# A change to a kernel

A Trainium2 kernel in raw Bass. Each change is traced through the code before it is run; then its result is given, and at the end why.

## The inputs

From the reference program:

~~~python
D_MODEL = 1024
BATCH = 1
SEQ = 2048
DEPTH = 1
CTX_LEN = 256
GRID_W = 64
SSD_HEADS = 8
SSD_HEAD_DIM = 64
SSD_WIDTH = SSD_HEADS * SSD_HEAD_DIM
SSD_GROUPS = 2
SSD_STATE = 64
SSD_CONV = 5
SSD_CHUNK = 128
SSD_XBC = SSD_WIDTH + 2 * SSD_GROUPS * SSD_STATE
DT_MIN = 0.001
DT_MAX = 0.1
GLA_HEADS = 4
GLA_KEY_DIM = 64
GLA_VAL_DIM = 128
GLA_QK = GLA_HEADS * GLA_KEY_DIM
GLA_WIDTH = GLA_HEADS * GLA_VAL_DIM
GLA_GATE_RANK = 16
GLA_GATE_NORM = 16.0
GLA_CHUNK = 64
MIX_WIDTH = SSD_WIDTH + GLA_WIDTH
IN_DIM = SSD_WIDTH + SSD_XBC + SSD_HEADS + 2 * GLA_QK + 2 * GLA_WIDTH + GLA_GATE_RANK
N_EXPERTS = 32
N_EXPERT_GROUPS = 8
EXPERTS_PER_GROUP = N_EXPERTS // N_EXPERT_GROUPS
TOP_K = 2
EXPERT_FF = 512
MOE_BLOCK = 128
NORM_EPS = 1e-6
kernel_name = 'hybrid_ssd_gla_moe_prefix_dit'
~~~

The reference program's inputs, by name, type and shape:

~~~text
x: float32 [1, 2048, 1024]
c: float32 [1, 1024]
ctx: float32 [1, 256, 1024]
c_ctx: float32 [1024]
w_mod: float32 [1, 1024, 6144]
b_mod: float32 [1, 6144]
norm1_g: float32 [1, 1024]
norm2_g: float32 [1, 1024]
w_in: float32 [1, 1024, 2840]
conv_w: float32 [1, 5, 768]
conv_b: float32 [1, 768]
dt_bias_f: float32 [1, 8]
dt_bias_b: float32 [1, 8]
a_log_f: float32 [1, 8]
a_log_b: float32 [1, 8]
d_skip: float32 [1, 8]
ssd_norm_g: float32 [1, 512]
gk_up_f: float32 [1, 16, 256]
gk_bias_f: float32 [1, 256]
gk_up_b: float32 [1, 16, 256]
gk_bias_b: float32 [1, 256]
gla_norm_g: float32 [1, 128]
w_out: float32 [1, 1024, 1024]
w_router: float32 [1024, 32]
router_bias: float32 [32]
w_gate: float32 [1, 32, 1024, 512]
w_up: float32 [1, 32, 1024, 512]
w_down: float32 [1, 32, 512, 1024]
final_norm_g: float32 [1024]
~~~

## The kernel

This version passes the check below. Parts that the changes do not touch are left out, as marked.

~~~python
from contextlib import ExitStack
import concourse.bass as bass
from concourse import mybir
ALU = mybir.AluOpType
ACT = mybir.ActivationFunctionType
F32 = mybir.dt.float32
I32 = mybir.dt.int32
AX = mybir.AxisListType.X
P = 128
D = 1024
KT = D // P
SEQ = 2048
CTX = 256
GRP = 256
# ... lines 15 to 17 left out
LT = SEQ // P
SH, SP_, SN = 8, 64, 64
SW = SH * SP_
# ... lines 21 to 34 left out
NE, NG, EG = 32, 8, 4
# ... lines 36 to 48 left out
T_B, T_K, T_X = 0, 2 * SN, 2 * SN + GQK
T_V = T_X + SW
T_DT = T_V + GW
T_GF = T_DT + 2 * SH
T_LEN = T_GF + 2 * GQK
# ... lines 54 to 74 left out
def build(nc, A, out, debug=()):
# ... lines 76 to 89 left out
    with ExitStack() as top:
        def keep(name, shape, dt=F32):
            return top.enter_context(nc.sbuf_tensor(name, shape, dt))
        C = {n: keep(n, [P, P]) for n in ("ident", "ones", "gt", "lt", "gt_bd", "lt_bd")}
# ... lines 94 to 100 left out
        route = {
# ... lines 102 to 110 left out
        K = {"rec": [recs[:, T_LEN * b:T_LEN * (b + 1)] for b in range(3)], "qk": placed(spans, "right", "qk", 2, [P, 4, 4, P]),
# ... lines 112 to 159 left out
def constants(nc, A, C, slab, rows, loaded, small):
    w_d = A["w_mod"].rearrange("l (k p) (n c) -> l n p k c", p=P, c=MW)[0]
    with ExitStack() as ctx:
        sem = Names(nc, ctx, "cst")
# ... lines 164 to 183 left out
        def _(pool):
            n = 0
            for name in ("ident", "le_bd", "ge_bd", "gt_bd", "lt_bd"):
                pool.memset(C[name][:, :], 1.0 if name != "ident" else 0.0).then_inc(made, 1)
# ... lines 188 to 213 left out
        mm = pe.matmul(acc[32 * j:32 * j + 32, :], cond[:, k, :], slab[:, k - ks[0], :], start=(k < 4), stop=(k >= 4))
# ... lines 215 to 217 left out
        mm = pe.matmul(turn[:, m, :], line[:, m * P:(m + 1) * P], sel[:, :], start=True, stop=True)
    return mm
def modulation(nc, A, C, cond, sel, slab, rows, loaded, small, xg, x_loaded, w_in_sb, w_small, w_in_loaded):
    mod = C["mod"]
    with ExitStack() as ctx:
        sem = Names(nc, ctx, "mod")
# ... lines 224 to 248 left out
        def _(pe):
            pe.wait_ge(small, 16 * 9)
            pe.transpose(rows_t[:, :], rows[:, :], C["ident"][0:N_ROWS, 0:N_ROWS]).then_inc(turned, 1)
# ... lines 252 to 264 left out
            dve.tensor_reduce(sel[:, :], C["ident"][:, :].rearrange("p (j c) -> p c j", j=4)[:, 0:2, :], AX, ALU.add)
# ... lines 266 to 281 left out
def projection(nc, A, C, K, xg, x_loaded, w, w_small, w_loaded, cond, sel, tok_rec, feat_rec, ht_rec):
    mod, ident = C["mod"], C["ident"]
# ... lines 284 to 289 left out
    with ExitStack() as ctx:
        sem = Names(nc, ctx, "prj")
# ... lines 292 to 307 left out
        quarters = sb("quarters", [P, GRP])
# ... lines 309 to 324 left out
        small_ps, small_done, dt_ps, dt_done, g_ps, abs_done, exp_done, ln_done, min_done, g_done = (
            sem(n) for n in ("small_product", "quarters_copied", "dt_product", "dt_copied", "g_product",
# ... lines 327 to 349 left out
        def _(sp):
# ... lines 351 to 355 left out
            for d, n in enumerate(("f", "b")):
                sp.dma_start(K["nega"][:, SH * d:SH * (d + 1)], A[f"a_log_{n}"].to_broadcast([P, SH])).then_inc(a_loaded, 16)
# ... lines 358 to 361 left out
            def load_w(k):
                for n, o in enumerate((O_Z, O_G)):
                    sp.dma_start(w_raw[k % 3][:, n, :], A["w_in"][0][k * P:(k + 1) * P, o:o + SW]).then_inc(K["w_loaded"][k % 3], 16)
            def body(it, use, buf, is_ctx, after):
# ... lines 366 to 375 left out
                if not is_ctx:
                    for s in range(2):
# ... lines 378 to 380 left out
                        sp.dma_start(tok_g[it][:, s, :], tm[buf][s]).then_inc(stored[buf] if after is not None else K["last_stored"], 16)
# ... lines 382 to 384 left out
                if SPLIT <= it < LAT_GROUPS:
                    sp.wait_ge(K["w_lo_done"], it - SPLIT + 1)
# ... lines 387 to 397 left out
        def _(act):
# ... lines 399 to 412 left out
            def body(it, use, buf, is_ctx, after):
                for n in range(5):
                    act.wait_ge(feat_ps, it * 5 + (n + 1))
                    if n < 3:
                        if n == 0 and not is_ctx:
                            act.wait_ge(conv_done, it)
                        act.activation(u_raw[:, 2 * n:2 * n + 2, :], pf[(n) % 2][:, :, :], ACT.Copy).then_inc(u_done, 1)
# ... lines 420 to 429 left out
                for s in range(2):
# ... lines 431 to 433 left out
                    act.activation((tm_ctx if is_ctx else tm[buf])[s][:, T_V:T_V + GW], pz[s][:, :], ACT.Copy).then_inc(tok_done, 1)
                for s in range(2):
# ... lines 436 to 438 left out
                    if s == 0:
                        act.wait_ge(junk_done, it * 4 + (8 if after is not None else 4))
# ... lines 441 to 446 left out
                if it == 1:
                    act.wait_ge(a_loaded, 32)
                    act.activation(K["nega"][:, :], K["nega"][:, :], ACT.Exp).then_inc(a_exp, 1)
# ... lines 450 to 452 left out
                if SPLIT <= it < LAT_GROUPS:
                    k = it - SPLIT
                    act.wait_ge(K["w_loaded"][k % 3], 32 * (k // 3 + 1))
                    act.activation(w_hi[:, k, :, :], w_raw[k % 3][:, :, :], ACT.Copy).then_inc(K["w_hi_done"], 1)
            steps(act, head, body)
        @block.gpsimd
        def _(pool):
# ... lines 460 to 463 left out
            def head(it, use, buf, is_ctx):
# ... lines 465 to 472 left out
                pool.tensor_scalar(rstd[:, :], rstd[:, :], 1.0 / D, EPS, ALU.mult, ALU.add).then_inc(rstd_done, 1)
# ... lines 474 to 480 left out
        def _(pe):
# ... lines 482 to 497 left out
            def body(it, use, buf, is_ctx, after):
# ... lines 499 to 545 left out
                for s in range(2):
                    pe.matmul(pz[s][:, :], quarters[:, s * P:(s + 1) * P], up[:, :], start=True, stop=True).then_inc(g_ps, 1)
                pe.wait_ge(silu_done, it + 1)
                pe.wait_ge(qk_done, it * 2 + 2)
                for s in range(2):
                    for half in range(2):
# ... lines 552 to 559 left out
                        for j, f in enumerate(tiles):
                            mm = pe.transpose(pt[q % 2][:, j * P:(j + 1) * P], fm[:, f, s * P:(s + 1) * P], ident[:, :])
                        mm.then_inc(back_ps, 1)
                if after is not None:
# ... lines 564 to 567 left out
        def _(dve):
            dve.wait_ge(w_loaded, 16 * KT + 16)
            dve.tensor_copy(w_small[:, :, 0:SH], w[:, :, O_DT - O_XBC:O_DT - O_XBC + SH]).then_inc(wsm_done, 1)
            for d in range(2):
                dve.tensor_reduce(sel_dt[:, SH * d:SH * (d + 1)], ident[:, :].rearrange("p (j c) -> p c j", j=4)[:, 0:SH, :], AX,
# ... lines 573 to 590 left out
            def body(it, use, buf, is_ctx, after):
# ... lines 592 to 613 left out
                dve.tensor_scalar(quarters[:, :], psm[:, 0:GRP], ident[:, ONE:ONE + 1], None, ALU.add).then_inc(small_done, 1)
                if after is not None:
                    head(*after)
                if after is not None:
# ... lines 618 to 650 left out
                if after is not None:
# ... lines 652 to 655 left out
                if it == 1:
                    dve.wait_ge(a_exp, 1)
                    dve.tensor_scalar(K["nega"][:, :], K["nega"][:, :], -1.0, None, ALU.mult).then_inc(a_done, 1)
                if SPLIT <= it < LAT_GROUPS:
                    k = it - SPLIT
                    dve.wait_ge(K["w_hi_done"], k + 1)
                    dve.tensor_tensor(w_lo[:, k, :, :], w_raw[k % 3][:, :, :], w_hi[:, k, :, :].bitcast(F32), ALU.subtract).then_inc(K["w_lo_done"], 1)
# ... lines 663 to 670 left out
def chunks(nc, A, C, K, tok_rec, feat_rec, ht_rec, back_state, fwd_chunk, qk_rec, a_rows, zg_rec, w_gated):
# ... lines 672 to 676 left out
    with ExitStack() as ctx:
        sem = Names(nc, ctx, "chk")
# ... lines 679 to 682 left out
        w_his, w_los, w_raw = ([K[n][0], sb(n, [P, KT - KA, 2, SW], F32R)] for n in ("w_hi", "w_lo")), None, K["w_raw"]
        w_his, w_los = w_his
        nega = K["nega"]
        def half(pair, k):
            return pair[0][:, k, :, :] if k < KA else pair[1][:, k - KA, :, :]
        rec, qk, zg, fc, st = (K[n] for n in ("rec", "qk", "zg", "fc", "st"))
        feat = [sb(f"feat{b}", [P, F_TILES, P]) for b in range(NR)]
        ht = [K["hT"][:, :, P:2 * P], K["hT"][:, :, 0:P]]
        x_hi, x_lo = ([sb(f"{n}{b}", [P, KT, P], F32R) for b in range(2)] for n in ("x_hi", "x_lo"))
        ar = [sb(f"ar{b}", [2 * SH, P]) for b in range(2)]
        ex, kend, xw = sb("ex", [P, 2, GQK]), sb("kend", [P, 2, GQK]), sb("xw", [P, 2, SW])
# ... lines 694 to 697 left out
        gate_bc, wo_raw = sb("gate_bc", [P, D]), sb("wo_raw", [P, SW])
# ... lines 699 to 703 left out
        w_loaded, w_hi_done, w_lo_done, last_stored = (K[n] for n in ("w_loaded", "w_hi_done", "w_lo_done", "last_stored"))
        rec_loaded = [sem(f"rec{b}_loaded") for b in range(NR)]
        ht_loaded = [sem(f"ht{b}_loaded") for b in range(2)]
        fc_stored, ar_stored, qk_stored, zg_stored = ([sem(f"{n}{b}_stored") for b in range(2)] for n in ("fc", "ar", "qk", "zg"))
        st_saved = [sem(f"st{b}_saved") for b in range(3)]
# ... lines 709 to 730 left out
        def _(sp):
            def load_w(k):
                for n, o in enumerate((O_Z, O_G)):
                    sp.dma_start(w_raw[k % NW][:, n, :], A["w_in"][0][k * P:(k + 1) * P, o:o + SW]).then_inc(w_loaded[k % NW], 16)
# ... lines 735 to 738 left out
            def load(i):
                if i > CT:
                    sp.dma_start(rec[i % NR][:, :], tok_rec[at(i)]).then_inc(rec_loaded[i % NR], 16)
# ... lines 742 to 747 left out
            for i in range(TILES):
# ... lines 749 to 762 left out
                if CT <= i < LAST:
# ... lines 764 to 767 left out
                    sp.dma_start(back_state[at(i)], st[i % 3][:, :, :].rearrange("p a b -> p (a b)")).then_inc(st_saved[i % 3], 16)
# ... lines 769 to 783 left out
        def _(pool):
            for j in range(2 * KT):
                k, half = j // 2, slice(SW * (j % 2), SW * (j % 2 + 1))
# ... lines 787 to 793 left out
        def _(act):
            def weights(ks):
                for k in ks:
                    act.wait_ge(w_loaded[k % NW], 32 * (k // NW + 1))
                    act.activation(half(w_his, k), w_raw[k % NW][:, :, :], ACT.Copy).then_inc(w_hi_done, 1)
            def features(i):
# ... lines 800 to 803 left out
                act.activation(x_hi[b][:, :, :], ht[b], ACT.Copy).then_inc(x_hi_done, 1)
            def exponentials(i):
# ... lines 806 to 818 left out
                if i >= CT:
                    act.activation(fc[b][:, FC_A:FC_LEN], small[:, 32:48], ACT.Copy).then_inc(small_read, 1)
# ... lines 821 to 830 left out
            def spread_c(i):
# ... lines 832 to 836 left out
                for g in range(2):
                    op = act.activation(cz[64 * g:64 * g + 64, g, :], f[64 * g:64 * g + 64, 1, :], ACT.Copy)
                op.then_inc(cz_done, 1)
            def rows(i):
# ... lines 841 to 844 left out
                act.activation(ar[b][:, :], small[0:2 * SH, 64:192], ACT.Copy).then_inc(ar_done, 1)
            def forward(i):
                b = i % 2
                act.wait_ge(ends_done, 3 * i + 3)
                act.activation(fc[b][:, FC_DEC:FC_DEC + 4], ends[b][:, 16:20], ACT.Copy).then_inc(fwd_done, 1)
                act.wait_ge(grow_done, i + 1 + latents(i + 1))
                act.activation(fc[b][:, FC_DEC + 4:FC_A].rearrange("p (a c) -> p a c", a=2),
                               grow[b][:, 0:2, :].rearrange("p a (c t) -> p a c t", c=2)[:, :, :, 63], ACT.Copy).then_inc(fwd_done, 1)
                act.wait_ge(next_done, i + 1)
                for n, src in enumerate((wide, early, late)):
                    act.activation(fc[b][:, 256 * n:256 * n + 256], src[:, 0:256], ACT.Copy).then_inc(fwd_done, 1)
            def gated(i):
# ... lines 857 to 859 left out
                for n, done in enumerate((z_ps, g_ps)):
                    act.wait_ge(done, latents(i + 1))
# ... lines 862 to 880 left out
        def _(pe):
            def sums(i):
                r = rec[i % NR]
# ... lines 884 to 900 left out
            def gate_product(i, n, done):
# ... lines 902 to 910 left out
                mm.then_inc(done, 1)
            def scores(i):
                pe.wait_ge(small_read, latents(i + 1))
                pe.transpose(small[0:2 * SH, 64:192], fc[i % 2][:, FC_A:FC_LEN], C["ident"][:, :])
                pe.wait_ge(cz_done, latents(i + 1))
                pe.matmul(small[:, 192:448], feat[i % NR][:, 0, :], cz[:, :, :].rearrange("p g i -> p (g i)"), start=True, stop=True).then_inc(scores_ps, 1)
            def products(i):
                r = rec[i % NR]
# ... lines 919 to 934 left out
            for n, to in enumerate((early, late)):
                for j in range(4):
                    mm = pe.matmul(to[:, P * j:P * (j + 1)], C["mod"][:, 2 * KT + 4 * n + j, 0:1].to_broadcast([P, P]), C["ident"][:, :],
# ... lines 938 to 959 left out
        def _(dve):
            dve.memset(st[0][:, :, :], 0.0).then_inc(zeroed, 1)
# ... lines 962 to 971 left out
            def log_decays(i):
# ... lines 973 to 975 left out
                dve.tensor_tensor(dta[i % 2][:, :], rec[i % NR][:, T_DT:T_DT + 2 * SH], nega[:, :], ALU.mult).then_inc(dta_done, 1)
            def weighted(i):
                r = rec[i % NR]
# ... lines 979 to 988 left out
                dve.tensor_tensor(xw[:, :, :].rearrange("p d (h c) -> p d h c", h=SH),
                                  r[:, T_X:T_X + SW].rearrange("p (h c) -> p h c", h=SH).unsqueeze(1).to_broadcast([P, 2, SH, SP_]),
# ... lines 991 to 1006 left out
            def timed_scores(i):
                r, n = rec[i % NR], latents(i)
# ... lines 1009 to 1017 left out
            def states(i):
                now, nxt, e, w = st[i % 3], st[(i + 1) % 3], ends[i % 2], grow[i % 2]
# ... lines 1020 to 1040 left out
            def out_weight(j):
                k, half = j // 2, slice(SW * (j % 2), SW * (j % 2 + 1))
                dve.wait_ge(gate_done, 2)
                dve.wait_ge(wo_loaded, 16 * j + 16)
                gain = C["cols"][:, R_SG + k:R_SG + k + 1] if k < SW // P else C["cols"][:, R_GG:R_GG + 1]
# ... lines 1046 to 1070 left out
def mixer(nc, A, C, K, route, tok_rec, feat_rec, back_state, fwd_chunk, qk_rec, a_rows, zg_rec, w_gated, x_mid, h_rows):
    mod, ident = C["mod"], C["ident"]
# ... lines 1073 to 1076 left out
    with ExitStack() as ctx:
        sem = Names(nc, ctx, "mix")
# ... lines 1079 to 1082 left out
        rec = [K["rec"][b][:, T_X:T_GF] for b in (2, 1)]
        zg, qks, fch = ([K[n][b] for b in (1, 0)] for n in ("zg", "qk", "fc"))
        bst = [K["st"][b] for b in (2, 1)]
        cT = [sb(f"cT{b}", [P, P]) for b in range(2)]
        st = [sb(f"st{b}", [P, 3, 256]) for b in range(2)]
        abc = sb("abc", [P, 2, SH, P])
# ... lines 1089 to 1094 stand in the diff
        junk, xD = K["rec"][0][:, 0:D], K["rec"][0][:, D:D + SW]
        am, both = sb("am", [P, 2, 4, P]), sb("both", [P, 2, 2, P])
        m = sb("m", [P, D])
        m_hi, m_lo = sb("m_hi", [P, KT, P], F32R), sb("m_lo", [P, KT, P], F32R)
        x1 = [sb(f"x1{b}", [P, D]) for b in range(2)]
        xs, xsT = sb("xs", [P, D]), sb("xsT", [P, KT, P])
        ssm, ssx = sb("ssm", [P, 8]), sb("ssx", [P, 1])
        rs, rsx = sb("rs", [P, 8]), sb("rsx", [P, 1])
        py, po, at, tr = ps("py"), ps("po"), ps("at"), ps("tr")
        mhalf, eps_done, eps_added = sb("mhalf", [P, 4]), sem("mhalf_set"), sem("eps_added")
        shift_bc = sb("shift_bc", [P, D])
        w_raw = [x1[0][:, :], x1[1][:, :], xs[:, :], xsT[:, :, :].rearrange("p k c -> p (k c)")]
        NW = len(w_raw)
        ctx_fc = [junk, m]
        front_loaded, rec_loaded, x_loaded, zg_loaded = ([sem(f"{n}{b}_loaded") for b in range(2)] for n in ("front", "rec", "x", "zg"))
# ... lines 1110 to 1119 left out
        y_ps, at_ps, am_done, both_done, o_ps = (
            sem(n) for n in ("y_product", "attn_product", "attn_masked", "attn_summed", "o_product"))
        y_sum, y_gated, y_sq, y_rs, y_done = (sem(n) for n in ("y_sum", "y_gated", "y_square", "y_rstd", "y_normed"))
        o_sq, o_rs, o_normed, o_done = (sem(n) for n in ("o_square", "o_rstd", "o_normed", "o_gated"))
# ... lines 1124 to 1130 stand in the diff
        @block.sync
        def _(sp):
            for t in range(CT):
                sp.dma_start(ctx_fc[t][:, 0:FC_A], fwd_chunk[t][:, 0:FC_A]).then_inc(ctx_loaded, 16)
            sp.dma_start(skip[:, :], A["d_skip"].to_broadcast([P, SH])).then_inc(setup, 16)
            sp.dma_start(w_rt[:, :, :], A["w_router"].rearrange("(k p) e -> p k e", p=P)).then_inc(setup, 16)
# ... lines 1137 to 1144 left out
            def load(t):
# ... lines 1146 to 1154 left out
                sp.dma_start(rec[b], tok_rec[t + CT][:, T_X:T_GF]).then_inc(rec_loaded[b], 16)
# ... lines 1156 to 1187 left out
        def _(pool):
# ... lines 1189 to 1192 left out
            def skipped(t):
# ... lines 1194 to 1197 left out
                pool.tensor_tensor(xD[:, :].rearrange("p (h c) -> p h c", h=SH), rec[t % 2][:, 0:SW].rearrange("p (h c) -> p h c", h=SH),
                                   skip[:, :].unsqueeze(2).to_broadcast([P, SH, SP_]), ALU.mult).then_inc(skip_done, 1)
            eps = [0]
            def rstd(to, of, w, square, done, n):
# ... lines 1202 to 1205 left out
                pool.tensor_tensor(to, to, mhalf[:, 0:w], ALU.pow).then_inc(done, 1)
            skipped(0)
            for n in range(LT + 1):
                now, before, _ = tiles(n)
                if now is not None:
# ... lines 1211 to 1219 left out
                if before is not None:
# ... lines 1221 to 1228 left out
        def _(act):
            def split_m(t, n):
                act.wait_ge(mt_ps, 2 * t + n + 1)
                act.activation(m_hi[:, 4 * n:4 * n + 4, :], tr[:, n, :].rearrange("p (a b) -> p a b", a=4), ACT.Copy).then_inc(hi_done, 1)
            def decays(t, g):
                act.wait_ge(seg_done, 2 * t + g + 1)
                act.activation(E[:, 4 * g:4 * g + 4, :], E[:, 4 * g:4 * g + 4, :], ACT.Exp).then_inc(seg_exp, 1)
            def inter_decays(t):
                act.wait_ge(cs_loaded, 64 * t + 64)
# ... lines 1238 to 1247 stand in the diff
                    act.wait_ge(y_rs, t)
                    act.wait_ge(o_sq, 4 * t)
                if t >= 2:
                    act.wait_ge(x_sq, t - 1)
                act.activation(junk[:, 0:SW], m[:, 0:SW], ACT.Square, scale=SW ** -0.5, accum_out=ssm[:, 4:5]).then_inc(y_sq, 1)
            def normed_y(t):
                act.wait_ge(y_rs, t + 1)
                act.activation(m[:, 0:SW], m[:, 0:SW], ACT.Copy, scale=rs[:, 4:5]).then_inc(y_done, 1)
            def squares_x(t):
# ... lines 1257 to 1261 left out
                act.activation(junk[:, :], x1[t % 2][:, :], ACT.Square, scale=D ** -0.5, accum_out=ssx[:, :]).then_inc(x_sq, 1)
            def squares_o(t):
# ... lines 1264 to 1267 left out
                for h in range(GH):
                    act.activation(junk[:, GV * h:GV * (h + 1)], po[:, h % 2, P * (h // 2):P * (h // 2 + 1)], ACT.Square, scale=GV ** -0.5,
# ... lines 1270 to 1274 left out
            def weights(ks):
                for k in ks:
                    act.wait_ge(w_loaded[k % NW], 16 * (k // NW + 1))
                    act.activation(w_hi[:, k, :], w_raw[k % NW], ACT.Copy).then_inc(w_hi_done, 1)
# ... lines 1279 to 1286 left out
            for n in range(LT + 2):
                now, before, done = tiles(n)
                if before is not None:
# ... lines 1290 to 1293 left out
                if now is not None:
# ... lines 1295 to 1297 left out
                if done is not None:
                    turned_x(done)
                if now is not None:
                    if now + 1 < LT:
# ... lines 1302 to 1307 stand in the diff
        @block.tensor
        def _(pe):
            for n, part in enumerate((4, 3)):
                if n:
                    pe.wait_ge(spread_done, 2 * n)
                for j in range(KT):
                    mm = pe.matmul(tr[:, j // 4, P * (j % 4):P * (j % 4 + 1)], mod[:, part * KT + j, 0:1].to_broadcast([P, P]), ident[:, :],
# ... lines 1315 to 1317 left out
            for k in range(KT):
                mm = pe.matmul(po[:, 0, 0:NE], mod[:, 3 * KT + k, 0:1].to_broadcast([P, P]), w_rt[:, k, :], start=(k == 0), stop=(k == KT - 1))
# ... lines 1320 to 1322 left out
            def turned_m(t, n):
# ... lines 1324 to 1326 left out
                for j in range(4):
                    mm = pe.transpose(tr[:, n, P * j:P * (j + 1)], m[:, P * (4 * n + j):P * (4 * n + j + 1)], ident[:, :])
                mm.then_inc(mt_ps, 1)
            def turned_x(t):
                pe.wait_ge(xs_done, t + 1)
                pe.wait_ge(am_done, min(2 * (t + 2) + 2, 2 * LT))
                for n in range(2):
                    for j in range(4):
                        mm = pe.transpose(at[:, n, P * j:P * (j + 1)], xs[:, P * (4 * n + j):P * (4 * n + j + 1)], ident[:, :])
                    mm.then_inc(xt_ps, 1)
# ... lines 1337 to 1345 left out
                            mm = pe.matmul(tr[:, n, :], a[:, k, :], w[:, k, 512 * n:512 * (n + 1)], start=(k == 0 and i == 0),
                                           stop=(k == KT - 1 and i == 2))
                            if k == KT - 1 and i == 2:
                                mm.then_inc(op_ps, 1)
# ... lines 1350 to 1360 stand in the diff
                if t >= 2:
                    pe.wait_ge(rec_loaded[t % 2], 32 * (t // 2))
                if t:
                    pe.wait_ge(y_sum, t)
                for h in range(SH):
                    pe.matmul(py[:, h // 4, 64 * (h % 4):64 * (h % 4) + 64], M[:, h, :], rec[t % 2][:, 64 * h:64 * h + 64],
# ... lines 1367 to 1377 left out
            def attn(t):
# ... lines 1379 to 1382 left out
                if t >= 3:
                    pe.wait_ge(xt_done, 2 * (t - 3) + 2)
# ... lines 1385 to 1389 left out
            def gla(t):
                r, qd = rec[t % 2], qks[t % 2][:, 0, :, :]
# ... lines 1392 to 1398 left out
                if t >= 3:
                    pe.wait_ge(log_done, t - 2)
                for pair in range(2):
                    for hh in range(2):
                        h = 2 * pair + hh
                        pe.matmul(po[:, hh, P * pair:P * (pair + 1)], both[:, hh, pair, :], r[:, M_V + GV * h:M_V + GV * (h + 1)],
                                  start=True, stop=False, skip_group_check=True)
                    for d, s_in in enumerate((st[t % 2], bst[t % 2])):
                        for c in range(2):
                            for hh in range(2):
                                mm = pe.matmul(po[64 * c:64 * c + 64, hh, P * pair:P * (pair + 1)],
                                               qd[64 * hh:64 * hh + 64, 2 * d + pair, 64 * c:64 * c + 64],
                                               s_in[64 * hh:64 * hh + 64, 1 + c, P * pair:P * (pair + 1)],
                                               start=False, stop=(d == 1), skip_group_check=True)
                mm.then_inc(o_ps, 1)
            for n in range(LT + 2):
# ... lines 1415 to 1420 stand in the diff
                    turned_m(before, 1)
                if now is not None:
                    gla(now)
                if done is not None:
                    turned_x(done)
                if before is not None:
# ... lines 1427 to 1432 stand in the diff
            for b in range(2):
                dve.memset(st[b][:, :, :], 0.0).then_inc(zeroed, 1)
            dve.wait_ge(zeroed, 2)
            def state_mid(i, t):
                f, now = fch[i % 2] if i >= CT else ctx_fc[i], st[i % 2]
# ... lines 1438 to 1444 left out
            def state_next(i, t):
                f, now, nxt = fch[i % 2] if i >= CT else ctx_fc[i], st[i % 2], st[(i + 1) % 2]
                if t is not None and t:
# ... lines 1448 to 1454 left out
                                             in1=f[:, 512 + P * pair:512 + P * (pair + 1)], op0=ALU.mult, op1=ALU.add)
                dve.wait_ge(decayed, i + 1)
                dve.tensor_tensor(nxt[:, 0, :], nxt[:, 0, :], f[:, 0:256], ALU.add).then_inc(next_done, 1)
            dve.wait_ge(ctx_loaded, 16 * CT)
# ... lines 1459 to 1464 stand in the diff
                    dve.tensor_copy(spread[:, 512 * h:512 * h + 512], tr[:, h, :]).then_inc(spread_done, 1)
            dve.wait_ge(shift_ps, 1)
            dve.tensor_copy(rt_shift[:, :], po[:, 0, 0:NE]).then_inc(shift_done, 1)
            dve.wait_ge(spread_done, 4)
# ... lines 1469 to 1501 left out
            def split_m(t, n):
                dve.wait_ge(hi_done, 2 * t + n + 1)
                dve.tensor_tensor(m_lo[:, 4 * n:4 * n + 4, :], tr[:, n, :].rearrange("p (a b) -> p a b", a=4),
# ... lines 1505 to 1511 stand in the diff
                for hh in range(2):
                    dve.wait_ge(at_ps, t + 1)
                    mask = incl_bd[:, :, :].unsqueeze(2).to_broadcast([P, 2, 2, P])
# ... lines 1515 to 1520 left out
            def gated_y(t):
# ... lines 1522 to 1525 left out
                dve.tensor_tensor(m[:, 0:SW].rearrange("p (g c) -> p g c", g=2), py[:, :, 0:256], xD[:, :].rearrange("p (g c) -> p g c", g=2), ALU.add).then_inc(y_sum, 1)
# ... lines 1527 to 1529 left out
                dve.tensor_tensor(m[:, 0:SW], m[:, 0:SW], zg[t % 2][:, 0, :], ALU.mult).then_inc(y_gated, 1)
# ... lines 1531 to 1536 left out
            def scaled_x(t):
                if t:
                    dve.wait_ge(xt_ps, 2 * t)
# ... lines 1540 to 1543 left out
            def gated_o(t):
# ... lines 1545 to 1547 left out
                dve.tensor_tensor(m[:, SW:D].rearrange("p (a b c) -> p b a c", a=2, b=2), po[:, :, 0:256].rearrange("p b (a c) -> p b a c", a=2),
                                  rs[:, 0:4].rearrange("p (a b) -> p b a", b=2).unsqueeze(3).to_broadcast([P, 2, 2, GV]), ALU.mult).then_inc(o_normed, 1)
                dve.wait_ge(o_normed, t + 1)
                dve.tensor_tensor(m[:, SW:D], m[:, SW:D], zg[t % 2][:, 1, :], ALU.mult).then_inc(o_done, 1)
            segment(0, 0)
            segment(0, 1)
            decayed_scores(0)
            decayed_c(0)
            for n in range(LT + 2):
                now, before, done = tiles(n)
# ... lines 1558 to 1563 stand in the diff
                    weights(range(NW))
                if before is not None:
                    split_m(before, 0)
                    split_m(before, 1)
                if n == 1:
                    weights(range(NW, KT))
                if now is not None:
# ... lines 1571 to 1574 left out
                if now is not None:
                    gated_o(now)
                if more:
                    decayed_scores(now + 1)
                    decayed_c(now + 1)
# ... lines 1580 to 1587 stand in the diff
def load_part(sp, A, weights, w_loaded, n, e, place):
    sp.dma_start(weights[n][:, place, :].rearrange("p a (k f) -> p (a k) f", k=FF // P if n == 2 else KT),
                 A[("w_gate", "w_up", "w_down")[n]][0][e].rearrange("(k p) f -> p k f", p=P)).then_inc(w_loaded[n], 16)
def slots(nc, A, C, route, toks, weights, w_loaded, x_mid, h_rows):
    logits, plan = route["logits"], route["plan"]
    with ExitStack() as ctx:
        sem = Names(nc, ctx, "slt")
# ... lines 1595 to 1598 left out
        s, sel, selm, eq = (sb(n, [P, LT, NE]) for n in ("sig", "sel", "selm", "eq"))
        hot = [sb(f"hot{j}", [P, LT, NE]) for j in range(2)]
        both, base = sb("both", [P, LT, NE]), sb("base", [P, LT, NE])
        bias = sb("bias", [P, NE])
# ... lines 1603 to 1605 left out
        down_g, down_e = sb("down_g", [P, NG]), sb("down_e", [P, NE])
        best = sb("best", [P, LT])
        wsum = sb("wsum", [P, LT])
        prior = sb("prior", [P, LT + 1, NE])
        limits = sb("limits", [P, 16])
        over = sb("over", [P, NE, 16])
        nblk, bend, bstart = sb("nblk", [P, NE]), sb("bend", [P, NE]), sb("bstart", [P, NE])
        diag, ncol, lec = sb("diag", [NE, NE]), sb("ncol", [NE, 1]), sb("lec", [NE, NE])
        past = sb("past", [1, TAB, NE])
# ... lines 1615 to 1625 left out
        spare = sb("spare", [P, D])
        excl, tot, pb = ps("excl", [P, LT, NE]), ps("tot", [P, LT, NE]), ps("pb", [P, 512])
# ... lines 1628 to 1634 left out
        def _(sp):
            sp.dma_start(bias[:, :], A["router_bias"].rearrange("(a e) -> a e", a=1).to_broadcast([P, NE])).then_inc(bias_loaded, 16)
# ... lines 1637 to 1642 left out
        def _(act):
            act.activation(s[:, :, :], logits[:, :, :], ACT.Sigmoid).then_inc(sig_done, 1)
        @block.tensor
        def _(pe):
# ... lines 1647 to 1650 left out
            pe.matmul(pb[:, 0:NE], C["ones"][0:NE, :], lec[:, :], start=True, stop=True).then_inc(bend_ps, 1)
# ... lines 1652 to 1658 left out
        def _(pool):
            pool.iota(down_g[:, :], pattern=[[-1, NG]], base=NG, channel_multiplier=0,
                      allow_small_or_imprecise_dtypes=True).then_inc(made, 1)
            pool.iota(down_e[:, :], pattern=[[-1, NE]], base=NE, channel_multiplier=0,
# ... lines 1663 to 1679 left out
        def _(dve):
            done = [0]
            def then(ins):
                done[0] += 1
                ins.then_inc(chain, 1)
                dve.wait_ge(chain, done[0])
            def over_e(x):
                return x.unsqueeze(2).to_broadcast([P, LT, NE])
# ... lines 1688 to 1690 left out
            then(dve.tensor_tensor(sel[:, :, :], s[:, :, :], bias[:, :].unsqueeze(1).to_broadcast([P, LT, NE]), ALU.add))
# ... lines 1692 to 1700 left out
            then(dve.tensor_reduce(best[:, :], gscore[:, :, :], AX, ALU.max))
# ... lines 1702 to 1704 left out
            then(dve.tensor_reduce(best[:, :], geq[:, :, :], AX, ALU.max))
# ... lines 1706 to 1712 left out
            for j in range(2):
                then(dve.tensor_reduce(best[:, :], selm[:, :, :], AX, ALU.max))
                then(dve.tensor_tensor(eq[:, :, :], selm[:, :, :], over_e(best[:, :]), ALU.is_equal))
                then(dve.tensor_tensor(eq[:, :, :], eq[:, :, :], down_e[:, :].unsqueeze(1).to_broadcast([P, LT, NE]), ALU.mult))
                then(dve.tensor_reduce(best[:, :], eq[:, :, :], AX, ALU.max))
# ... lines 1718 to 1722 left out
            for j in range(2):
                then(dve.tensor_tensor(eq[:, :, :], hot[j][:, :, :], s[:, :, :], ALU.mult))
                then(dve.tensor_reduce(route["gate"][:, :, j], eq[:, :, :], AX, ALU.add))
            then(dve.tensor_tensor(wsum[:, :], route["gate"][:, :, 0], route["gate"][:, :, 1], ALU.add))
            then(dve.reciprocal(wsum[:, :], wsum[:, :]))
            then(dve.tensor_tensor(route["gate"][:, :, :], route["gate"][:, :, :], wsum[:, :].unsqueeze(2).to_broadcast([P, LT, 2]), ALU.mult))
# ... lines 1729 to 1732 left out
            then(dve.tensor_tensor(over[:, :, :], prior[:, LT, :].unsqueeze(2).to_broadcast([P, NE, 16]),
                                   limits[:, :].unsqueeze(1).to_broadcast([P, NE, 16]), ALU.is_gt))
            then(dve.tensor_reduce(nblk[:, :], over[:, :, :], AX, ALU.add))
            then(dve.tensor_scalar(nblk[:, :], nblk[:, :], 1.0, None, ALU.max))
            then(dve.tensor_tensor(diag[:, :], nblk[0:NE, :], C["ident"][0:NE, 0:NE], ALU.mult))
            then(dve.tensor_reduce(ncol[:, :], diag[:, :], AX, ALU.add))
            dve.tensor_scalar(lec[:, :], C["le"][0:NE, 0:NE], ncol[:, :], None, ALU.mult).then_inc(lec_done, 1)
            dve.wait_ge(bend_ps, 1)
            then(dve.tensor_copy(bend[:, :], pb[:, 0:NE]))
# ... lines 1742 to 1744 left out
            then(dve.tensor_tensor(base[:, :, :], base[:, :, :], bstart[:, :].unsqueeze(1).to_broadcast([P, LT, NE]), ALU.add))
            for j in range(2):
                then(dve.tensor_tensor(eq[:, :, :], hot[j][:, :, :], base[:, :, :], ALU.mult))
                then(dve.tensor_reduce(slot_f[:, :, j], eq[:, :, :], AX, ALU.add))
            then(dve.tensor_copy(route["slot"][:, :, :], slot_f[:, :, :]))
            then(dve.tensor_scalar(pos_i[:, :, :], route["slot"][:, :, :], P - 1, None, ALU.bitwise_and))
# ... lines 1751 to 1755 left out
            for c in range(4):
# ... lines 1757 to 1763 left out
                for n, of in enumerate((val, route["gate"])):
                    op = dve.tensor_tensor(parts[b][:, :, n, :], in_block[b][:, :, :], of[:, t, j].unsqueeze(2).to_broadcast([P, H, TAB]), ALU.mult)
                op.then_inc(parts_done, 1)
            def by_block(x):
                return x.unsqueeze(2).to_broadcast([1, TAB, NE])
            def by_expert(x):
                return x.unsqueeze(1).to_broadcast([1, TAB, NE])
            then(dve.tensor_scalar(last[:, :], bend[0:1, NE - 1:NE], -1.0, None, ALU.add))
            then(dve.tensor_tensor(blk[:, :], bnum[0:1, :], last[:, :].to_broadcast([1, TAB]), ALU.min))
            then(dve.tensor_tensor(past[:, :, :], by_block(blk[:, :]), by_expert(bend[0:1, :]), ALU.is_ge))
            then(dve.tensor_reduce(eb[:, :], past[:, :, :], AX, ALU.add))
            then(dve.tensor_copy(plan[:, PL_ORDER:PL_ORDER + TAB], eb[:, :]))
            then(dve.tensor_scalar(plan[:, PL_PAR:PL_PAR + TAB], plan[:, PL_ORDER:PL_ORDER + TAB], 1, None, ALU.bitwise_and))
            then(dve.tensor_scalar(more[:, :], eb[:, :], 1.0, float(NE - 1), ALU.add, ALU.min))
# ... lines 1778 to 1780 left out
            then(dve.tensor_scalar(more[:, :], eb[:, :], float(NE - 1), None, ALU.is_lt))
            then(dve.tensor_tensor(due[:, :], due[:, :], more[:, :], ALU.mult))
            then(dve.tensor_copy(plan[:, PL_LOAD:PL_LOAD + TAB], due[:, :]))
            then(dve.tensor_tensor(npf[:, :], bnum[0:1, 0:MAXB].rearrange("p (a b) -> p a b", b=2)[:, :, 0],
                                   bend[0:1, NE - 1:NE].to_broadcast([1, MAXB // 2]), ALU.is_lt))
            then(dve.tensor_reduce(eb[:, 0:1], npf[:, :], AX, ALU.add))
# ... lines 1787 to 1791 left out
def experts(nc, A, C, route, toks, parts, w_loaded, h_rows, x_mid):
    mod, ident, plan = C["mod"], C["ident"], route["plan"]
# ... lines 1794 to 1797 left out
    with ExitStack() as ctx:
        sem = Names(nc, ctx, "exp")
# ... lines 1800 to 1805 left out
        xg = [sb(f"xg{b}", [P, D]) for b in range(2)]
# ... lines 1807 to 1809 left out
        yb = sb("yb", [P, D])
        to = [sb(f"to{b}", [P, 2], I32) for b in range(2)]
        gate_bc = sb("gate_bc", [P, D])
# ... lines 1813 to 1817 left out
        (pool_held, sync_held, act_held, idx_ready, gate_ps, gate_done, hi_done, lo_done, used, xt_ps,
         xhi_done, xlo_done, silu_done, h_done, ht_ps, hhi_done, hlo_done, y_copied, y_free, y_done, stored) = (
            sem(n) for n in ("pool_held", "sync_held", "act_held", "idx_ready", "gate_spread",
                             "gate_done", "w_hi_done", "w_lo_done", "piece_used", "x_transposed", "x_hi_done", "x_lo_done",
# ... lines 1822 to 1834 left out
        def _(sp):
            sp.wait_ge(gate_done, 2)
            def body(r, u):
                b = r * 2 + u
                with sp.If(entry(sp, b, PL_LOAD, 1) > 0):
                    order, par, e = entry(sp, b, PL_ORDER, NE - 1), entry(sp, b, PL_PAR, 1), entry(sp, b, PL_NEXT, NE - 1)
# ... lines 1841 to 1846 left out
        def _(pool):
# ... lines 1848 to 1855 left out
            for b in range(2, 4):
                pool.wait_ge(xt_ps, 2 * b - 2)
# ... lines 1858 to 1861 left out
            def body(r, u):
                b = r * 2 + u
                hold(pool, xt_ps, b * 2 + 6, pool_held)
# ... lines 1865 to 1879 left out
        def _(act):
            act.wait_ge(gate_done, 2)
            def high(s, part, half, place):
                act.activation(w_hi[:, s % 3:s % 3 + 1, :], raw(part, half, place), ACT.Copy).then_inc(hi_done, 1)
            def features(b, u):
                for q in range(2):
                    act.wait_ge(xt_ps, b * 2 + (q + 1))
                    act.activation(x_hi[u][:, 4 * q:4 * q + 4, :], tx[q][:, :].rearrange("p (a b) -> p a b", a=4),
                                   ACT.Copy).then_inc(xhi_done, 1)
# ... lines 1889 to 1898 left out
            order = entry(act, 1, PL_ORDER, NE - 1)
# ... lines 1900 to 1902 left out
            def body(r, u):
                b = r * 2 + u
                pars = [entry(act, b + n, PL_PAR, 1) for n in range(3)]
                orders = [entry(act, b + n, PL_ORDER, NE - 1) for n in range(3)]
# ... lines 1907 to 1915 left out
                act.activation(h_hi[:, :, :], ph[:, :].rearrange("p (k c) -> p k c", k=KF), ACT.Copy).then_inc(hhi_done, 1)
# ... lines 1917 to 1926 left out
        def _(pe):
            for j in range(KT):
                pe.matmul(pd[j // 4][:, P * (j % 4):P * (j % 4 + 1)], mod[:, 5 * KT + j, 0:1].to_broadcast([P, P]), ident[:, :],
                          start=True, stop=True).then_inc(gate_ps, 1)
            pe.wait_ge(gate_done, 2)
            def turn(b, use, u):
                pe.wait_ge(gathered[u], use * 16 + 16)
                for q in range(2):
                    if type(b) is not int or b:
                        pe.wait_ge(xlo_done, b * 2 + (q - 1))
                    for j in range(4):
                        mm = pe.transpose(tx[q][:, P * j:P * (j + 1)], xg[u][:, P * (4 * q + j):P * (4 * q + j + 1)], ident[:, :])
                    mm.then_inc(xt_ps, 1)
# ... lines 1940 to 1954 left out
            def body(r, u):
# ... lines 1956 to 1962 left out
                for j in range(KF):
                    mm = pe.transpose(ph[:, P * j:P * (j + 1)], h[:, P * j:P * (j + 1)], ident[:, :])
# ... lines 1965 to 1969 left out
                for half in range(2):
                    s = 6 + half
                    pe.wait_ge(lo_done, b * 6 + (s + 1 + CREDIT))
                    for k in range(2):
                        for n in range(2):
                            mm = product(s, b, pd[n], h_hi, h_lo, 2 * half + k, D * k + 512 * n, half + k == 0, half + k == 2)
# ... lines 1976 to 2029 left out
def combine(nc, A, x_mid, out):
# ... lines 2031 to 2033 left out
    with ExitStack() as ctx:
        sem = Names(nc, ctx, "cmb")
        def sb(name, shape, dt=F32):
            return ctx.enter_context(nc.sbuf_tensor(f"{name}_c", shape, dt))
        xr = [sb(f"x{b}", [P, D]) for b in range(LT)]
        o = [sb(f"o{b}", [P, D]) for b in range(NB)]
        junk, fg = sb("junk", [P, D]), sb("fg", [P, D])
# ... lines 2041 to 2048 left out
        def _(sp):
            for t in range(LT):
                sp.dma_start(xr[t][:, :], x_mid_t[t]).then_inc(x_loaded[t], 16)
                if t == 1:
                    sp.dma_start(fg[:, :], A["final_norm_g"].rearrange("(a d) -> a d", a=1).to_broadcast([P, D])).then_inc(fg_loaded, 16)
# ... lines 2054 to 2059 left out
        def _(pool):
            pool.memset(mhalf[:, :], -0.5).then_inc(half_done, 1)
            pool.wait_ge(half_done, 1)
            for t in range(LT):
                pool.wait_ge(ss_done, t + 1)
                pool.tensor_scalar(ss[t][:, :], ss[t][:, :], 1.0 / D, EPS, ALU.mult, ALU.add).then_inc(r_step, 1)
# ... lines 2066 to 2086 left out
_OUTS = [((1, SEQ, D), 'float32')]
# ... lines 2088 to 2103 left out
~~~

## The check

Each version is built for the chip and then run in the instruction-level simulator with its race detector on. The run must end, and the outputs must be finite and agree with the reference within bounds. A version can fail by a data race, a semaphore race, a deadlock, NaN or inf, wrong values, a read of memory that it has not written, or a refusal by the build. The simulator fills memory that was never written with NaN and refuses most reads of bytes that still belong to an earlier tile. The race detector takes semaphore waits and drains, with what follows from them, as order. Queue order serves between TensorE's matmuls and transposes, except in the row-tile case below; on another engine it does not order a compute instruction's write after an earlier compute instruction's read, whatever the distance. It also counts as data races, when nothing orders them, two engines on one PSUM bank and 32-partition quadrant, reads included; two matmuls from different row tiles of one tiling mode into one bank and quadrant; and two Pool instructions in which different Q7 cores both read or both write the same 16 partitions, the cores being counted from each operand's start partition. A wait on an engine's compute instruction covers its earlier compute instructions. Most reads of SBUF or PSUM bytes last written under another tensor's name are refused, padding included.

## Change 1, to the kernel above

~~~diff
--- before.py
+++ after.py
@@ -1089,6 +1089,7 @@
         cs = sb("cs", [P, 2, 4, P])
         w_hi, w_lo = sb("w_hi", [P, KT, D], F32R), sb("w_lo", [P, KT, D], F32R)
         w_rt, rt_shift = sb("w_rt", [P, KT, NE]), sb("rt_shift", [P, NE])
+        sum4, quarters = K["st"][0][:, 0, 0:NE], K["rec"][0][:, D + SW:D + SW + P]
         scale_bc, skip = sb("scale_bc", [P, D]), sb("skip", [P, SH])
         E, other = sb("E", [P, SH, P]), sb("other", [P, 4, P])
         M = sb("M", [P, SH, P])
@@ -1124,7 +1125,9 @@
         mt_ps, hi_done, lo_done, op_ps = (sem(n) for n in ("m_transposed", "m_hi_done", "m_lo_done", "out_product"))
         x_added, x_sq, x_rs, xs_done, rows_added = (
             sem(n) for n in ("x_added", "x_square", "x_rstd", "x_scaled", "rows_added"))
-        xt_ps, xt_done, log_ps, log_done = (sem(n) for n in ("x_transposed", "xT_done", "logits_product", "logits_done"))
+        xt_ps, xt_done, quarter_ps, quarter_done, log_ps, log_done = (
+            sem(n) for n in ("x_transposed", "xT_done", "logit_quarters", "quarters_copied", "logits_product", "logits_done"))
+        sum4_done = sem("sum_4_done")
         block = ctx.enter_context(nc.Block())
         def tiles(n):
             return tuple(t if 0 <= t < LT else None for t in (n, n - 1, n - 2))
@@ -1238,10 +1241,15 @@
                 act.activation(cs[:, :, :, :], cs[:, :, :, :], ACT.Exp).then_inc(cs_exp, 1)
             def turned_x(t):
                 if t:
-                    act.wait_ge(log_ps, t)
+                    act.wait_ge(quarter_ps, t)
                 for n in range(2):
                     act.wait_ge(xt_ps, 2 * t + n + 1)
                     act.activation(xsT[:, 4 * n:4 * n + 4, :], at[:, n, :].rearrange("p (a b) -> p a b", a=4), ACT.Copy).then_inc(xt_done, 1)
+            def quartered(t):
+                act.wait_ge(quarter_ps, t + 1)
+                if t:
+                    act.wait_ge(log_ps, t)
+                act.activation(quarters[:, :], po[:, 0, 256:256 + P], ACT.Copy).then_inc(quarter_done, 1)
             def squares_y(t):
                 act.wait_ge(y_gated, t + 1)
                 if t:
@@ -1302,6 +1310,8 @@
                         decays(now + 1, 0)
                         decays(now + 1, 1)
                         inter_decays(now + 1)
+                if done is not None:
+                    quartered(done)
                 if before is not None:
                     squares_x(before)
                     act.dma_start(x_mid_t[before], x1[before % 2][:, :]).then_inc(x1_stored[before % 2], 16)
@@ -1350,11 +1360,14 @@
             def router(t):
                 pe.wait_ge(xt_done, 2 * t + 2)
                 pe.wait_ge(o_normed, min(t + 3, LT))
-                if t:
-                    pe.wait_ge(log_done, t)
                 for k in range(KT):
-                    mm = pe.matmul(po[:, 0, 256:256 + NE], xsT[:, k, :], w_rt[:, k, :], start=(k == 0), stop=(k == KT - 1))
-                mm.then_inc(log_ps, 1)
+                    j = k % 4
+                    mm = pe.matmul(po[32 * j:32 * j + 32, 0, 256:256 + P], w_rt[:, k, :], xsT[:, k, :], start=(k < 4), stop=(k >= 4))
+                mm.then_inc(quarter_ps, 1)
+            def logit_sums(t):
+                pe.wait_ge(quarter_done, t + 1)
+                pe.wait_ge(sum4_done, 1)
+                pe.matmul(po[:, 0, 256 + P:256 + P + NE], quarters[:, :], sum4[:, :], start=True, stop=True).then_inc(log_ps, 1)
             def ssd(t):
                 h_f, h_b = st[t % 2], bst[t % 2]
                 pe.wait_ge(m_ready, 2 * t + 2)
@@ -1415,6 +1428,9 @@
                 now, before, done = tiles(n)
                 if now is not None:
                     attn(now)
+                if n >= 3:
+                    logit_sums(n - 3)
+                if now is not None:
                     ssd(now)
                 if before is not None:
                     turned_m(before, 0)
@@ -1427,6 +1443,7 @@
                     project(before, range(KT))
                 if done is not None:
                     router(done)
+            logit_sums(LT - 1)
         @block.vector
         def _(dve):
             incl_bd = C["incl_bd"]
@@ -1459,6 +1476,7 @@
             for i in range(CT):
                 state_mid(i, None)
                 state_next(i, None)
+            dve.tensor_reduce(sum4[:, :], ident[:, :].rearrange("p (j c) -> p c j", j=4), AX, ALU.add).then_inc(sum4_done, 1)
             for n, spread in enumerate((scale_bc, shift_bc)):
                 dve.wait_ge(spread_ps, n + 1)
                 for h in range(2):
@@ -1505,7 +1523,7 @@
                                   m_hi[:, 4 * n:4 * n + 4, :].bitcast(F32), ALU.subtract).then_inc(lo_done, 1)
             def logits(t):
                 dve.wait_ge(log_ps, t + 1)
-                dve.tensor_tensor(route["logits"][:, t, :], po[:, 0, 256:256 + NE], rt_shift[:, :], ALU.add).then_inc(log_done, 1)
+                dve.tensor_tensor(route["logits"][:, t, :], po[:, 0, 256 + P:256 + P + NE], rt_shift[:, :], ALU.add).then_inc(log_done, 1)
             def masked_attn(t):
                 if t:
                     dve.wait_ge(both_done, t)
@@ -1558,6 +1576,9 @@
                 more = now is not None and now + 1 < LT
                 if now is not None:
                     masked_attn(now)
+                if n >= 3:
+                    logits(n - 3)
+                if now is not None:
                     state_mid(now + CT, now)
                     state_next(now + CT, now)
                 if n == 0:
@@ -1580,8 +1601,7 @@
                 if before is not None:
                     residual(before)
                     scaled_x(before)
-                if done is not None:
-                    logits(done)
+            logits(LT - 1)
 TAB = MAXB + 4
 PL_ORDER, PL_PAR, PL_NEXT, PL_LOAD, PL_PAIRS = 0, TAB, 2 * TAB, 3 * TAB, 4 * TAB
 PL_LEN = PL_PAIRS + 1
~~~

### Trace

1. The hunks, in order.
   - Setup: `sum4` aliases `K["st"][0][:, 0, 0:NE]`, and `quarters` aliases `K["rec"][0][:, D + SW:D + SW + P]`.
   - Semaphores: `quarter_ps`, `quarter_done` and `sum4_done` are added.
   - ScalarE: `turned_x` waits on `quarter_ps` instead of `log_ps`. `quartered(t)` copies `po[:, 0, 256:384]` to `quarters`, and is called late in the step.
   - TensorE: `router` loses its `log_done` wait and writes four column tiles of `po` bank 0. `logit_sums` writes `po[:, 0, 384:416]`, at step t+3 after `attn`, with one last call after the loop.
   - VectorE: `sum4` is built by a reduce. `logits` reads columns 384:416, moves to step t+3 after `masked_attn`, and has one last call after the loop.

2. New aliases. `T_X` = 128 + 256 = 384, `T_V` = 896, `T_DT` = 1408, `T_GF` = 1424, `T_LEN` = 1936. `quarters` takes columns 1536:1664 of record 0. `junk` holds 0:1024 and `xD` holds 1024:1536, so nothing overlaps. The mixer's `rec` uses records 2 and 1, and its `bst` uses `K["st"]` 2 and 1, so record 0's tail and `st[0]` are free. Both are written before being read: `sum4` by the reduce, guarded by `pe.wait_ge(sum4_done, 1)`, and `quarters` by the copy, guarded by `quarter_done`.

3. Shapes and values. `ident` viewed as `p c j` with j=4 is [128, 32, 4]. Reduced over j, `sum4[p, c]` is 1 where p mod 32 = c. `router` uses stationary `w_rt[:, k, :]` (128×32) and moving `xsT[:, k, :]` (128×128), giving [32, 128] at partitions 32j. `logit_sums` uses stationary `quarters` (128×128 tokens) and moving `sum4` (128×32), giving [128 tokens, 32]. It adds the four quarters, so the numbers are right.

4. Accumulation flags. k = 0..3 start quadrants 0..3, and k = 4..7 add with stop. The Trainium skill's PSUM page says a start clears bits over the bank in the written quadrants only, so starting quadrant 1 leaves quadrant 0's open sum alone. All tiles contract over 128 rows, so there are no different row tiles. This is sound.

5. Trip counts. LT = 16 and n runs 0..17. `router(done)` covers t = 0..15 at n = 2..17. `logit_sums(n-3)` covers 0..14, and the last call covers 15. `logits` matches. Does any wait form a cycle? `router(t)` needs `o_normed` t+3 from `gated_o(t+2)` in the same step. `quartered(t)` then needs `quarter_ps`, and the next step's `logit_sums(t)` needs `quarter_done`. On the printed lines no producer sits behind its consumer: `attn` issues before `logit_sums`, and VectorE's `masked_attn` comes before `logits`. The contents of some ScalarE step lines (1290 to 1297) are left out.

6. The `quarters` buffer. Could `quartered(t)` overwrite it while `logit_sums(t-1)` still reads it? `if t: act.wait_ge(log_ps, t)` means logit sum t-1 is complete. Closed. `xsT` is likewise released by `quarter_ps` t, after router t-1's last matmul.

7. Bank 0 of `po`, middle trip n = 8. TensorE issues `logit_sums(5)`, then `gla(8)`, then `router(6)`. VectorE's `logits(5)` reads the bank in between. `gla(8)` holds `if t >= 3: pe.wait_ge(log_done, t - 2)`, that is `log_done` ≥ 6, the increment of `logits(5)`. `router(6)` follows that wait on the same queue, so the removed wait in `router` is replaced by the one in `gla`. ScalarE's `quartered(6)` follows `quarter_ps`, so it is ordered too. The first trip with a logit, n = 3, has `gla(3)` waiting for `log_done` ≥ 1, which is `logits(0)`.

8. n = 16: `now` is None, so there is no `gla`. TensorE issues `logit_sums(13)`, `turned_m(15, …)`, `turned_x(14)`, `project(15, …)`, `router(14)`. Is `logits(13)` done before `router(14)` writes bank 0? `log_done` is not waited on here. However, `project(15)` multiplies `m_lo`, which `split_m(15, …)` writes on VectorE in step 16, after `logits(13)`. The project's wait line is left out, but a `lo_done` wait there would cover the earlier read. On that footing this trip is ordered.

9. n = 17: `now` and `before` are both None, and `done` = 15. TensorE issues only `logit_sums(14)`, `turned_x(15)` and `router(15)`. VectorE's step 17 begins with `logits(14)`, which waits `log_ps` ≥ 15 and reads `po[:, 0, 384:416]`. What orders that read before `router(15)`?
   - `turned_x(15)` waits `xs_done` ≥ 16, from `scaled_x(15)` in VectorE step 16, before `logits(14)`. `am_done` is capped at 32, also older.
   - `router(15)` waits `xt_done` ≥ 32 and `o_normed` ≥ 16. The latter came from `gated_o(15)` in step 15.
   - `xt_done` 32 comes from ScalarE's `turned_x(15)`, which waits `quarter_ps` ≥ 15 and `xt_ps`, both TensorE increments. Nothing from `logits(14)` feeds it.
   - The `pe.wait_ge(log_done, t)` that once stood in `router` is gone, and the `gla` wait that replaced it does not run.

   So TensorE writes columns 256:384 of bank 0, all four quadrants, with no order against VectorE's read of columns 384:416 in that bank. The columns are disjoint, but the PSUM page says collisions go by bank and quadrant, not by address.

10. Remaining accesses in the tail. `quartered(15)` on ScalarE waits `quarter_ps` 16 and `log_ps` 15, neither of which follows `logits(14)`'s completion, so those two reads of bank 0 also lack order. `logit_sums(15)` waits only `quarter_done` 16 and the old `sum4_done`, and writes the very columns that `logits(14)` reads. That is a further unordered pair, this one with overlapping bytes.

11. Weighing. Values, shapes, aliases and counts hold, and the steady state is ordered through `gla`'s wait. The last step loses that cover. In time, `logits(14)` would probably finish while the eight transposes run, but the detector goes by waits, and no chain exists. The forecast is a data race on `po` bank 0 in the tail, between `router(15)` and `logits(14)`.

Verdict before the run: it fails with a data race (chance of passing: 7 in 100).

### Result

The version failed with a data race.

~~~text
PsumBankConflict: PSUM bank conflict (core 0): PE WRITE(po_m) and the earlier DVE READ(po_m) both use PSUM bank 2, partitions 0-31, and nothing orders them: the earlier instruction is DVE instruction #1358 and engine PE is only synchronized with DVE instructions through #1357.
Prior Instruction I-11665 : DVE TensorTensor wait:S[mix_logits_product]>=15 out=[dt.float32@logits_set+448:[[512, 128], [1, 32]]] in=[dt.float32@po_m_set+384:[[1024, 128], [1, 32]], dt.float32@rt_shift_m_set:[[32, 128], [1, 32]]] op=AluOpType.add  update:S[mix_logits_done]++1
Current Instruction I-10564 :  PE Matmult wait:S[mix_o_normed]>=16 out=[dt.float32@po_m_set+256:[[1024, 32], [1, 128]]] in=[dt.float32@xsT_m_set:[[1024, 128], [1, 128]], dt.float32@w_rt_m_set:[[256, 128], [1, 32]]] start_tensor_calc=True stop_tensor_calc=False tile_size=(128, 32) tile_position=(0, 0) 
~~~

## Trying a fix

Step 9 found this fault: PE waiting `mix_o_normed` >= 16 is `router(15)`, and DVE #1358, waiting `mix_logits_product` >= 15, is `logits(14)`. PE's order ends at #1357. `router` needs its own `log_done` >= t, since `gla` stops running; this also covers step 10's pairs.

~~~diff
--- before.py
+++ after.py
@@ -1361,4 +1361,6 @@
                 pe.wait_ge(xt_done, 2 * t + 2)
                 pe.wait_ge(o_normed, min(t + 3, LT))
+                if t:
+                    pe.wait_ge(log_done, t)
                 for k in range(KT):
                     j = k % 4
~~~

`router(15)` now waits for `logits(14)`, and `quartered(15)` and `logit_sums(15)` follow it through `quarter_ps` and `quarter_done`. No cycle appears: `logit_sums(t - 1)` is issued earlier in the step of `router(t)`, and `logits(t - 1)` needs only that product and earlier VectorE work. Through step 15 `gla` already demands the same count. The remaining risk is a fault in the tail or in the new column tiles that the race hid. Chance of passing: 91 in 100.

The patched version passed the check.

The run confirms that the restored wait orders the tail; the patched version was not run on a chip. The patch cures the fault and keeps the four column tiles and the later `logits`. It takes back one deleted wait and gives up only the overlap of `logits(14)` with `router(15)`. That no overlap of `logits(13)` with `router(14)` is given up as well rests on the left-out wait of `project` (step 8). Where `gla` runs, the wait repeats its count. A wait in `router` for t = 15 alone would also order this pair, but was not run.

## Why change 1 failed

The deciding rule comes from the check, and the Trainium skill's PSUM page agrees: two engines collide by bank and quadrant, not by address. Before the change, `pe.wait_ge(log_done, t)` in `router` protected these lines in every step, the tail included. The same page says that the hardware does not arbitrate, so a chip would be harmed whenever the two accesses overlap in time. That overlap is not run.

The trace in hindsight. The forecast was right, and step 9 decided it. Step 8 rested on the left-out wait line of `project`. The message names `router(15)` and not `router(14)`, which is consistent with that footing but does not print the line.

Step 10's two further pairs, `quartered(15)` and `logit_sums(15)` against `logits(14)`, are not in the message. In the patched version both follow `router(15)`, which now waits for `log_done` 15. Step 5's doubt about a cycle through left-out ScalarE lines is settled for the simulator by the patched version, whose waits include these and one more.

To carry over. When a software-pipelined change drops a wait because another call's wait covers it, trace the drain trips where that call is skipped, and check there everything that the dropped wait guarded, PSUM by bank and quadrant.
